# A change to a kernel

A Trainium2 kernel in raw Bass. Each change is traced through the code before it is run; then its result is given, and at the end why.

## The inputs

From the reference program:

~~~python
D_MODEL = 1024
BATCH = 1
SEQ = 512
DEPTH = 2
MLA_HEADS = 8
MLA_NOPE = 64
MLA_ROPE = 32
MLA_V = 64
MLA_Q_RANK = 768
MLA_KV_RANK = 256
DSA_HEADS = 4
DSA_DIM = 64
IDX_HEADS = 8
IDX_DIM = 32
DSA_TOPK_MAX = 256
RET_HEADS = 4
RET_DK = 64
RET_DV = 64
RET_CHUNK = 128
D_FF = 4 * D_MODEL
ROPE_THETA = 10000.0
EPS = 1e-6
Q_BLOCK = 128
MIX_WIDTH = MLA_HEADS * MLA_V + DSA_HEADS * DSA_DIM + RET_HEADS * RET_DV
MLA_COLS = (MLA_Q_RANK, MLA_KV_RANK, MLA_ROPE)
DSA_COLS = (DSA_HEADS * DSA_DIM, DSA_DIM, DSA_DIM, IDX_HEADS * IDX_DIM, IDX_DIM, IDX_HEADS)
RET_COLS = (RET_HEADS * RET_DK, RET_HEADS * RET_DK, RET_HEADS * RET_DV, RET_HEADS * RET_DV)
SPLITS = MLA_COLS + DSA_COLS + RET_COLS
IN_WIDTH = sum(SPLITS)
HEAD_DIM = 64
N_GDN = 6
N_NSA = 6
N_NSA_KV = 2
NSA_REP = N_NSA // N_NSA_KV
N_SB = 4
D_GDN = N_GDN * HEAD_DIM
D_NSA = N_NSA * HEAD_DIM
D_NSA_KV = N_NSA_KV * HEAD_DIM
D_SB = N_SB * HEAD_DIM
D_MIX = D_GDN + D_NSA + D_SB
GDN_CONV = 4
GDN_CHUNK = 64
def setup_inputs(seed=0):
    out = dict(first_inputs(seed))
    for name, value in second_inputs(seed + 1).items():
        if name != "x":
            out[name + "_2"] = value
    return out
def setup_inputs(seed=0):
    import zlib
    import numpy as np
    out = dict(_drawn_inputs(seed))
    spreads = {}
    factors = {'g_q': 6.91,
     'ln_mix_2': 4.99,
     'gdn_norm_2': 25.567,
     'nsa_pe_k_2': 8.0,
     'nsa_norm_2': 64.0,
     'sb_norm_2': 64.0,
     'ln_ffn_2': 7.472,
     'ln_ple_2': 64.0,
     'ple_norm_2': 185.747,
     'ln_final_2': 169.628,
     'nsa_pe_v_2': 8.0}
    for name, (base, spread) in spreads.items():
        noise = np.random.default_rng([zlib.crc32(name.encode()), seed]).standard_normal(out[name].shape)
        drawn = base * np.exp(spread * noise) if base else spread * noise
        out[name] = jnp.asarray(drawn.astype(out[name].dtype))
    for name, factor in factors.items():
        out[name] = (out[name] * factor).astype(out[name].dtype)
    return out
~~~

## The kernel

This version passes the check below. Parts that the changes do not touch are left out, as marked.

~~~python
import math
from contextlib import ExitStack, contextmanager
import numpy as np
import concourse.bass as bass
from concourse import mybir
from concourse.alu_op_type import AluOpType as ALU
F32 = mybir.dt.float32
F32R = mybir.dt.float32r
I32 = mybir.dt.int32
ACT = mybir.ActivationFunctionType
AX = mybir.AxisListType
P = 128
SEQ = 512
TT = SEQ // P
DM = 1024
DEPTH = 2
# ... lines 17 to 20 left out
MLA_H, MLA_NOPE, MLA_ROPE, MLA_V = 8, 64, 32, 64
MLA_QK = MLA_NOPE + MLA_ROPE
Q_RANK, KV_RANK = 768, 256
DSA_H, DSA_D, IDX_H, IDX_D = 4, 64, 8, 32
# ... lines 25 to 31 left out
A_AK = A_AQ + DSA_H * DSA_D
# ... lines 33 to 42 left out
HD = 64
GDN_H, NSA_H, NSA_G, SB_H = 6, 6, 2, 4
# ... lines 45 to 47 left out
CMP_LEN, CMP_STRIDE, CMP_HIDDEN = 32, 16, 128
N_CMP = (SEQ - CMP_LEN) // CMP_STRIDE + 1
# ... lines 50 to 69 left out
def chunks_of(rows, cols, width=512, deep=4, row0=0, col0=0):
# ... lines 71 to 102 left out
class Core:
    def __init__(self, nc, ctx):
        self.nc, self.ctx, self.old = nc, ctx, []
        self.n_stage = 0
        self.ps = ctx.enter_context(nc.psum_tensor("ps", [P, 8, BANK], F32))
# ... lines 108 to 112 left out
    def sb(self, name, shape, dt=F32):
        return self.ctx.enter_context(self.nc.sbuf_tensor(name, shape, dt))
    @contextmanager
    def stage(self, name, *signals):
        nc = self.nc
        self.n_stage += 1
        sems = [nc.alloc_semaphore(name=f"{name}{self.n_stage}_{s}") for s in signals]
        with nc.Block() as block:
            yield (block, *sems)
        for s in sems:
            nc.sync.sem_clear(s)
        for s in self.old:
            nc.release_semaphore(s)
        self.old = sems
    def banks(self, t):
        return self.ps[:, t, :]
# ... lines 129 to 162 left out
    def __init__(self, core, ctx, name, n_chunks, hi_made, lo_made, gain=None):
# ... lines 164 to 207 left out
    (sh, sl), (mh, ml) = stationary, moving
    nc.tensor.matmul(bank, sh, mh, start=start, stop=False)
    nc.tensor.matmul(bank, sh, ml, start=False, stop=False)
    return nc.tensor.matmul(bank, sl, mh, start=False, stop=stop)
def norm_transpose(c, name, src, groups, gain, half, hl, load=None):
    nc = c.nc
    G = len(groups)
    with ExitStack() as ctx:
        sb = lambda n, s: ctx.enter_context(nc.sbuf_tensor(name + n, s, F32))
# ... lines 217 to 270 left out
def gemm_tokens(c, name, aT, k_tiles, n_chunks, out, add=None, k0=0):
# ... lines 272 to 349 left out
    def __init__(self, nc, qT, qhl, n, order=None):
        self.nc, self.qT, self.qhl, self.n, self.order = nc, qT, qhl, n, order
# ... lines 352 to 358 left out
def transpose_tiles(c, name, jobs, also_pool=None, also_act=None, first_dve=None, wait_source=None, by_dve=None):
# ... lines 360 to 448 left out
def relu_squared_gemm(c, name, hl, F, u):
    nc = c.nc
    per_chunk, deep = 4, DM // P // 4
    with ExitStack() as ctx:
        r = ctx.enter_context(nc.sbuf_tensor(name + "r", [P, 4, SEQ], F32))
        y = ctx.enter_context(nc.sbuf_tensor(name + "y", [P, 4, SEQ], F32))
        with c.stage(name, "hi", "lo", "filled", "relu_done", "squared", "his", "los") as (
# ... lines 456 to 481 left out
            def _(act):
# ... lines 483 to 500 left out
                nc.scalar.copy(u[:, 0, F - 1, :], y[:, (F - 1) % 4, :]).then_inc(his, 1)
# ... lines 502 to 523 left out
class TokenSplit:
    def __init__(self, c, hl, src, turned, his, los):
        self.c, self.hl, self.src = c, hl, src
        self.turned, self.his, self.los = turned, his, los
    def turn(self, t):
        for k in range(8):
            ins = self.c.nc.tensor.transpose(self.c.ps[:, 2 * t + k // 4, (k % 4) * P:(k % 4 + 1) * P],
                                             self.src(t, k), self.c.ident)
            if k % 4 == 3:
                ins.then_inc(self.turned, 1)
    def views(self, t, b):
        bank = self.c.banks(2 * t + b).rearrange("p (k n) -> p k n", n=P)
        part = lambda half: self.hl[:, half, 4 * b:4 * b + 4, t * P:(t + 1) * P]
        return bank, part(0), part(1)
    def high(self, act, t):
        for b in range(2):
            bank, hi, _ = self.views(t, b)
            act.wait_ge(self.turned, 2 * t + b + 1)
            self.c.nc.scalar.copy(hi, bank).then_inc(self.his, 1)
# ... lines 543 to 551 left out
class ResidualNorm:
    def __init__(self, c, w, parts, aT, k0, x, split, sems, free, ready, scaled=None):
        self.c, self.w, self.parts, self.aT, self.k0, self.x, self.split = c, w, parts, aT, k0, x, split
        self.filled, self.added, self.squares, self.meaned, self.rooted, self.rows = sems
# ... lines 556 to 605 left out
    def scale(self, dve, t):
        dve.wait_ge(self.rooted, t + 1)
        if t >= 2:
            dve.wait_ge(self.split.turned, 2 * t - 2)
# ... lines 610 to 687 left out
        self.bank = bank or (lambda n, t: (n % 2) * TT + t)
# ... lines 689 to 747 left out
    sb = sin.unsqueeze(2).broadcast_to(shape)
# ... lines 749 to 760 left out
class IndexSearch:
    def __init__(self, c, rows, qiT, kiT, rel, tmp, score, best, cos, sin, sems):
        self.c, self.rows, self.qiT, self.kiT, self.rel, self.tmp = c, rows, qiT, kiT, rel, tmp
        self.score, self.best, self.cos, self.sin = score, best, cos, sin
        self.roped, self.turned, self.act_kept, self.dve_kept, self.dots, self.rectified, self.summed, self.step = sems
# ... lines 766 to 769 left out
    def mask(self, t):
# ... lines 771 to 774 left out
    def turn(self, pe, banks):
# ... lines 776 to 781 left out
        ins.then_inc(self.turned, 1)
# ... lines 783 to 786 left out
        ins.then_inc(self.turned, 1)
    def keep_queries(self, act, banks):
        act.wait_ge(self.turned, 1)
        self.c.nc.scalar.copy(self.qiT[:, 0, :], self.c.banks(banks[0]))
        self.c.nc.scalar.copy(self.qiT[:, 1, :], self.c.banks(banks[1])).then_inc(self.act_kept, 1)
    def keep_key(self, dve, banks):
        dve.wait_ge(self.turned, 2)
        self.c.nc.vector.tensor_copy(self.kiT, self.c.banks(banks[2])).then_inc(self.dve_kept, 1)
    def dot(self, pe, u, bank):
# ... lines 796 to 802 left out
        self.c.nc.tensor.matmul(self.c.ps[:, bank, 0:(t + 1) * P], self.qiT[b:b + 32, h // 4, t * P:(t + 1) * P],
                                self.kiT[b:b + 32, 0:(t + 1) * P], start=True, stop=True).then_inc(self.dots, 1)
    def rectify(self, act, u, bank):
        t, h = self.units[u]
        nk = (t + 1) * P
        act.wait_ge(self.dots, u + 1)
# ... lines 809 to 857 left out
def projections_a(c, hl, gains, half, proj, q, kcat, cos32, sin32, scratch, score, best, small_loads):
# ... lines 859 to 869 left out
    with ExitStack() as ctx:
        sb = lambda n, s: ctx.enter_context(nc.sbuf_tensor("ain_" + n, s, F32))
        ssq, rstd = sb("ssq", [P, 3 * TT]), sb("rstd", [P, 3 * TT])
        with c.stage("ain", "hi", "lo", "x_turned", "x_his", "x_los", "squares", "meaned", "rooted", "in_filled",
# ... lines 874 to 886 left out
            whole = lambda bank: bank
# ... lines 888 to 908 left out
            def dots_of(pe, n, slot):
                at = 0
                for key, many in dots_in.items():
                    if key == (n, slot):
                        for u in range(at, at + many):
                            bank = dot_at[u][1]
                            if u < 4 or (n == 3 and dot_at[u - 4][0] == 2):
                                first.wait_kept(pe, n - 1, bank % 4)
                            search.dot(pe, u, bank)
                    at += many
# ... lines 919 to 1084 left out
class DeltaGates:
    def __init__(self, c, zab, rows, half, qkv, g, a, e, ea, norm, sq, sems):
        self.c, self.zab, self.rows, self.half, self.qkv, self.g = c, zab, rows, half, qkv, g
# ... lines 1088 to 1090 left out
        W = GDN_H * HD
# ... lines 1092 to 1105 left out
        nc.scalar.activation(self.e, self.e, ACT.Exp, scale=-1.0).then_inc(self.magnitudes, 1)
# ... lines 1107 to 1110 left out
    def decays_made(self, dve):
# ... lines 1112 to 1116 left out
        nc.vector.scalar_tensor_tensor(out=self.a, in0=self.a, scalar=-1.0, in1=self.rowsH(self.ea), op0=ALU.mult,
                                       op1=ALU.mult).then_inc(self.decays, 1)
# ... lines 1119 to 1123 left out
    def cumulate(self, pe, bank):
        nc, n = self.c.nc, TT * GDN_H
        pe.wait_ge(self.decays, 1)
# ... lines 1127 to 1153 left out
    def total(self, dve, t):
        dve.wait_ge(self.squared, t + 1)
        self.c.nc.vector.tensor_reduce(self.norm[:, t, :], self.sq[:, t % 2, :].rearrange("p (h d) -> p h d", d=HD),
                                       AX.X, ALU.add).then_inc(self.summed, 1)
# ... lines 1158 to 1164 left out
    def scale(self, dve):
        nc, H = self.c.nc, GDN_H
# ... lines 1167 to 1172 left out
        nc.vector.tensor_tensor(self.q4, self.q4, wide(self.norm[:, :, 0:H]), ALU.mult).then_inc(self.normed, 1)
        nc.vector.tensor_tensor(self.k4, self.k4, wide(self.norm[:, :, H:]), ALU.mult).then_inc(self.normed, 1)
        nc.vector.tensor_tensor(self.v4, self.v4, wide(self.g["beta"]), ALU.mult).then_inc(self.normed, 1)
def projections_b(c, hl, cols, rows, half, proj, zab, qkv, g, sT, scratch, cos, sin, pos_i, small_loads):
# ... lines 1177 to 1186 left out
    with ExitStack() as ctx:
        sb = lambda n, s: ctx.enter_context(nc.sbuf_tensor("bin_" + n, s, F32))
# ... lines 1189 to 1191 left out
        with c.stage("bin", "hi", "lo", "meaned", "rooted", "rows", "x_turned", "x_his", "x_los",
# ... lines 1193 to 1207 left out
            whole = lambda bank: bank
# ... lines 1209 to 1275 left out
            def keep_turned_act(act, f):
                act.wait_ge(c_turned, f + 1)
                nc.scalar.copy(*turned_view(f)).then_inc(c_act, 1)
# ... lines 1279 to 1483 left out
class ReluSquared:
# ... lines 1485 to 1507 left out
    def high(self, act, f):
        act.wait_ge(self.squared, self.base + f + 1)
        self.c.nc.scalar.copy(self.u[:, 0, f, :], self.y[:, f % 4, :]).then_inc(self.his, 1)
# ... lines 1511 to 1548 left out
def out_and_feed_forward(c, mix, hl, gain, half, u, r, y):
# ... lines 1550 to 1552 left out
    with ExitStack() as ctx:
        sb = lambda n, s: ctx.enter_context(nc.sbuf_tensor("aff_" + n, s, F32))
        ssq, rstd, junk = sb("ssq", [P, TT, 2]), sb("rstd", [P, TT, 1]), sb("junk", [P, BANK])
        xn = y[:].rearrange("p f s -> p (f s)").rearrange("p (b n) -> p b n", b=2)
        with c.stage("aff", "hi", "lo", "mix_turned", "mix_his", "mix_los", "out_filled", "out_added", "squares",
# ... lines 1558 to 1566 left out
            pair = lambda j, n: [list(range(j, j + n)), list(range(j + n, j + 2 * n))]
# ... lines 1568 to 1632 left out
class ConvGate:
# ... lines 1634 to 1666 left out
        cw, a, bank = self.weight(f), self.acc[:, (self.all + f) % 4, :], self.c.banks(f % 8)
# ... lines 1668 to 1688 left out
    def high(self, act, m):
        act.wait_ge(self.timed, self.base + m + 1)
        self.c.nc.scalar.copy(self.u[:, 0, m, :], self.silus[:, m, :]).then_inc(self.his, 1)
# ... lines 1692 to 1721 left out
class LayerTail:
# ... lines 1723 to 1737 left out
    def high_p(self, act):
        for k in range(2):
            act.wait_ge(self.p_turned, k + 1)
            self.c.nc.scalar.copy(self.pT[:, 0, k, :], self.c.banks(k)).then_inc(self.p_his, 1)
# ... lines 1742 to 1880 left out
def out_and_conv_feed_forward(c, mix, hl, cols, rows, half, p_dram, u, acc, silus, ple, pT, ple_row,
# ... lines 1882 to 1885 left out
    with ExitStack() as ctx:
        sb = lambda n, s: ctx.enter_context(nc.sbuf_tensor("bff_" + n, s, F32))
# ... lines 1888 to 1893 left out
        with c.stage("bff", "hi", "lo", "mix_turned", "mix_his", "mix_los", "out_filled", "out_added", "squares",
# ... lines 1895 to 1910 left out
            pair = lambda j, n: [list(range(j, j + n)), list(range(j + n, j + 2 * n))]
# ... lines 1912 to 2009 left out
    sb = sin.unsqueeze(2).broadcast_to(shape)
# ... lines 2011 to 2020 left out
    def __init__(self, scores, values, mask, out, gate=None):
        self.scores, self.values, self.mask, self.out, self.gate = scores, values, mask, out, gate
def softmax_attention(c, name, pairs, place, meanwhile=None, beside=None, ready=None):
# ... lines 2024 to 2029 left out
    with ExitStack() as ctx:
        sb = lambda n, s: ctx.enter_context(nc.sbuf_tensor(name + n, s, F32))
# ... lines 2032 to 2037 left out
        with c.stage(name, "placed", "scores", "maxed", "probs", "turned", "probsT", "lastT", "outs", "lifted", "returned",
                     "kept", "step", "pool_step", "beside_done") as (
                block, placed, scores, maxed, probs, turned, probsT, lastT, outs, lifted, returned, kept, step_sem,
# ... lines 2041 to 2048 left out
            def _(pe):
                for i in range(U + 6):
                    if i < U:
# ... lines 2052 to 2057 left out
                        ident, mask = pairs[h // 2].mask(t)
# ... lines 2059 to 2063 left out
                    if 0 <= u < U:
# ... lines 2065 to 2072 left out
                        ins.then_inc(turned, 1)
# ... lines 2074 to 2100 left out
            def _(dve):
                step = Steps(dve, step_sem)
                for i in range(U + 7):
                    if i < U:
                        nk = (units[i][1] + 1) * P
                        dve.wait_ge(scores, i + 1)
                        nc.vector.tensor_reduce(negmax[:, i % 8:i % 8 + 1], c.ps[:, i % 4, 0:nk],
                                                AX.X, ALU.max, negate=True).then_inc(maxed, 1)
# ... lines 2109 to 2111 left out
                    if begins(u):
                        h = units[u][0]
                        dve.wait_ge(turned, u + 1)
# ... lines 2115 to 2125 left out
                    if ends_pair(u):
                        n = units[u][0] // 2
                        pair = pairs[n]
# ... lines 2129 to 2134 left out
                        if pair.gate is None:
                            nc.vector.tensor_tensor(pair.out, o, wide, ALU.mult).then_inc(kept, 1)
                        else:
                            step(nc.vector.tensor_tensor(tmp[:], o, wide, ALU.mult))
                            nc.vector.tensor_tensor(pair.out, pair.out, tmp[:], ALU.add).then_inc(kept, 1)
            @block.scalar
            def _(act):
                for i in range(U + 2):
                    if i < U:
# ... lines 2144 to 2146 left out
                        if i >= 3:
                            act.wait_ge(turned, i - 2)
# ... lines 2149 to 2154 left out
                    if 0 <= u < U and not begins(u):
                        h, t = units[u]
                        act.wait_ge(turned, u + 1)
                        if t == last - 1 and h >= 2:
                            act.wait_ge(outs, h - 1)
                        nc.scalar.copy(kept_of(u), turned_of(u)).then_inc(probsT, 1)
def retention(c, name, qT, kT, v, decay, out, gate, g_ret, var, beside, queries):
    nc = c.nc
    with ExitStack() as ctx:
        sb = lambda n, s: ctx.enter_context(nc.sbuf_tensor(name + n, s, F32))
        inner = sb("inner", [P, RET_H, TT, SEQ])
        sq, warm = sb("sq", [P, RET_H, TT, HD]), sb("warm", [P, 1])
        with c.stage(name, "dots", "inners", "outs", "kept", "step", "squares", "q_his", "q_los") as (
                block, dots, inners, outs, kept, step_sem, squares, q_his, q_los):
            @block.tensor
            def _(pe):
                def dot_pairs(k):
                    pair, j = k // TT, k % TT
                    if k >= 3:
                        pe.wait_ge(inners, 2 * (k - 2))
                    for b in range(2):
                        r = slice(HD * b, HD * (b + 1))
                        nc.tensor.matmul(c.ps[:, 2 * (k % 3) + b, 0:SEQ - j * P],
                                         kT[r, pair, j * P:(j + 1) * P], qT[r, pair, j * P:SEQ],
                                         start=True, stop=True).then_inc(dots, 1)
# ... lines 2180 to 2199 left out
            def _(dve):
                step = Steps(dve, step_sem)
                for i in range(RET_H * TT):
                    pair, j, b = i // (2 * TT), i // 2 % TT, i % 2
                    dve.wait_ge(dots, i + 1)
                    nc.vector.tensor_tensor(inner[:, 2 * pair + b, j, 0:SEQ - j * P],
                                            c.ps[:, 2 * (i // 2 % 3) + b, 0:SEQ - j * P],
                                            decay[:, 2 * pair + b, 0:SEQ - j * P], ALU.mult).then_inc(inners, 1)
# ... lines 2208 to 2220 left out
            def _(act):
# ... lines 2222 to 2225 left out
                for h in range(RET_H):
# ... lines 2227 to 2229 left out
                    nc.scalar.copy(out[:, :, h, :], o).then_inc(kept, 1)
# ... lines 2231 to 2237 left out
def head_norm(c, name, src, heads, gain, dst, half, center=False, gate=None, scratch=None):
    nc = c.nc
    shape = [P, TT, heads, HD]
    with ExitStack() as ctx:
        sb = lambda n, s: ctx.enter_context(nc.sbuf_tensor(name + n, s, F32))
        y, sq = scratch or (sb("y", shape)[:], sb("sq", shape)[:])
        mean, ssq = sb("mean", [P, TT, heads]), sb("ssq", [P, TT, heads])[:]
        with c.stage(name, "summed", "power", "rstd", "step") as (
# ... lines 2246 to 2255 left out
            def _(dve):
# ... lines 2257 to 2264 left out
                nc.vector.tensor_reduce(ssq, sq, AX.X, ALU.add).then_inc(summed, 1)
# ... lines 2266 to 2275 left out
        sb = lambda m, s: ctx.enter_context(c.nc.sbuf_tensor(name + m, s, F32))
# ... lines 2277 to 2311 left out
def conv_gemm(c, name, hl, widths, taps, weight, acc, silu_out, times=None):
# ... lines 2313 to 2318 left out
    with ExitStack() as ctx, c.stage(name, "hi", "lo", "filled", "convolved", "silus", "step", "timed",
# ... lines 2320 to 2380 left out
        def _(act):
            def high(m):
                if m >= 0:
                    act.wait_ge(timed, m + 1)
                    nc.scalar.copy(u[:, 0, m, :], silu_out(m)).then_inc(his, 1)
# ... lines 2386 to 2407 left out
def rows_norm(c, name, src, gain, half, out):
    nc = c.nc
    with ExitStack() as ctx:
        sb = lambda n, s: ctx.enter_context(nc.sbuf_tensor(name + n, s, F32))
        junk, rstd = sb("junk", [P, DM]), sb("rstd", [P, TT])
        with c.stage(name, "squares", "mean", "rooted", "rows") as (block, squares, mean, rooted, rows):
# ... lines 2414 to 2432 left out
class HeadNorm:
# ... lines 2434 to 2439 left out
    def total(self, dve):
        dve.wait_ge(self.squared, 1)
        self.nc.vector.tensor_reduce(self.ssq, self.sq, AX.X, ALU.add).then_inc(self.summed, 1)
    def weigh(self, dve, t):
        dve.wait_ge(self.summed, 1)
        self.nc.vector.tensor_tensor(self.src[:, t], self.src[:, t], self.gain.broadcast_to([P] + self.shape[2:]),
                                     ALU.mult).then_inc(self.squared, 1)
    def root(self, pool):
        pool.wait_ge(self.summed, 1)
        self.nc.gpsimd.tensor_scalar(self.ssq, self.ssq, 1.0 / HD, EPS, ALU.mult, ALU.add).then_inc(self.powered, 1)
        pool.wait_ge(self.powered, 1)
        self.nc.gpsimd.tensor_tensor(self.ssq, self.ssq, self.half[:, 0:1].unsqueeze(2).broadcast_to(self.shape[0:3]),
                                     ALU.pow).then_inc(self.powered, 1)
    def scale(self, dve):
# ... lines 2454 to 2460 stand in the diff
    units = [(s, h) for s in sizes for h in range(H)]
    U, both = len(units), len(units) - H
    sl = [slice(t * P, (t + 1) * P) for t in range(TT)]
    four = lambda m: m.unsqueeze(1).broadcast_to([P, TT, P])
    by4 = lambda a: a.rearrange("p (t n) -> p t n", t=TT)
    W = TT * HD
    low, high = slice(0, HD), slice(HD, P)
# ... lines 2468 to 2478 stand in the diff
        def _(pe):
            def turn(bank, src):
                for t in range(TT):
                    for r in halves:
                        ins = nc.tensor.matmul(ps(bank, t, r), tile(src, t, r), c.ident[r, r], start=True, stop=True)
                return ins
            def turn_start(h):
                pe.wait_ge(started, h + 1)
                if h >= 2:
                    pe.wait_ge(X_kept, h - 1)
                turn(6 + h % 2, XT[:, h, :]).then_inc(turned, 1)
            for h in range(H):
# ... lines 2491 to 2512 stand in the diff
                        pe.wait_ge(X_kept, i + 1)
                    else:
                        pe.wait_ge(X_grown, i - H + 1)
                    if i >= 2:
                        pe.wait_ge(Y_kept, i - 1)
                    else:
                        pe.wait_ge(decays, H)
                        pe.wait_ge(LT_made, H)
                    for t in range(TT):
                        if s < HD:
                            for r in halves:
                                ins = nc.tensor.matmul(ps(i % 2, t, r), LT4[r, h, t, r], tile(X[:, h, :], t, r),
                                                       start=True, stop=True)
                        else:
                            ins = nc.tensor.matmul(ps(i % 2, t, high), LT4[low, h, t, high], tile(X[:, h, :], t, low),
                                                   start=True, stop=True)
                    ins.then_inc(Ys, 1)
                u = i - 2
                if 0 <= u < U:
                    s, h = units[u]
                    pe.wait_ge(Y_kept, u + 1)
                    if u >= 2:
                        pe.wait_ge(masked, u - 1)
                    if u >= H:
                        pe.wait_ge(XT_grown, u - H + 1)
                    for t in range(TT):
                        if s < HD:
                            for r in halves:
                                ins = nc.tensor.matmul(ps(2 + u % 2, t, r), tile(Y[:, u % 4, :], t, r),
                                                       tile(XT[:, h, :], t, r), start=True, stop=True)
                        else:
                            ins = nc.tensor.matmul(ps(2 + u % 2, t, low), tile(Y[:, u % 4, :], t, high),
                                                   tile(XT[:, h, :], t, high), start=True, stop=True)
                    ins.then_inc(Zs, 1)
                m = i - 4
                if 0 <= m < both:
                    pe.wait_ge(masked, m + 1)
                    if m >= 2:
                        pe.wait_ge(X_grown, m - 1)
                    turn(4 + m % 2, M[:, m % 8, :]).then_inc(M_turned, 1)
        @block.scalar
        def _(act):
            def keep_start(h):
# ... lines 2556 to 2562 stand in the diff
                    ins = nc.scalar.activation(dec[:, h % 2, sl[t]], c.ps[:, h % 2, sl[t]], ACT.Exp,
                                               bias=g["minus_g"][:, t, h:h + 1])
# ... lines 2565 to 2573 stand in the diff
                r = slice(0, P) if s < HD else high
                nc.scalar.copy(Y[r, i % 4, :], c.ps[r, i % 2, 0:W]).then_inc(Y_kept, 1)
                if s == HD:
                    act.wait_ge(XT_grown, i - H + 1)
                    for r in halves:
# ... lines 2579 to 2598 stand in the diff
                ins.then_inc(cut, 1)
            for i in range(U + 2):
                if i < U:
                    s, h = units[i]
                    dve.wait_ge(Zs, i + 1)
                    if s == HD:
                        nc.vector.tensor_scalar(whole4[low, h, :, high], by4(c.ps[low, 2 + i % 2, 0:W]), -1.0, None,
                                                ALU.mult).then_inc(masked, 1)
                    else:
                        if i >= 8:
                            dve.wait_ge(XT_grown, i - 7)
                            dve.wait_ge(M_turned, i - 7)
                        nc.vector.tensor_tensor(by4(M[:, i % 8, :]), by4(c.ps[:, 2 + i % 2, 0:W]),
                                                c.cst(f"high{s}").unsqueeze(1).broadcast_to([P, TT, HD]), ALU.mult
                                                ).then_inc(masked, 1)
                m = i - 2
                if 0 <= m < both:
                    h = units[m][1]
                    dve.wait_ge(M_turned, m + 1)
                    if m < H:
                        dve.wait_ge(X_kept, m + 1)
                    else:
                        dve.wait_ge(X_grown, m - H + 1)
                    nc.vector.tensor_tensor(X[:, h, :], X[:, h, :], c.ps[:, 4 + m % 2, 0:W], ALU.add
# ... lines 2623 to 2632 left out
        def _(pool):
            nc.gpsimd.memset(whole4[high, :, :, low], 0.0).then_inc(cleared, 1)
            pool.wait_ge(cleared, 1)
            for i in range(TT):
                fade_keys(pool, i)
            for h in range(H):
                xt = by4(XT[:, h, :])
                pool.wait_ge(cut, h + 1)
                nc.gpsimd.tensor_tensor(xt, xt, c.cst("ident64").unsqueeze(1).broadcast_to([P, TT, HD]), ALU.add
                                        ).then_inc(started, 1)
                if h < TT:
                    fade_keys(pool, TT + h)
            for i, (s, h) in enumerate(units):
                if i == 14:
                    norm.root(pool)
                if 20 <= i < 20 + TT:
                    t = i - 20
                    nc.gpsimd.tensor_tensor(z4[:, t], z4[:, t], z_gain.broadcast_to([P, H, HD]), ALU.mult)
# ... lines 2651 to 2653 left out
                if i >= H:
                    pool.wait_ge(XT_grown, i - H + 1)
                else:
                    pool.wait_ge(started, i + 1)
                nc.gpsimd.tensor_tensor(XT[:, h, :], XT[:, h, :], M[:, i % 8, :], ALU.add).then_inc(XT_grown, 1)
def delta_scan(c, name, g, XT, attnT, qeT, vb, minus_wT, vn, out, z4, half):
    nc = c.nc
    H = GDN_H
    A = H // 2
    sl = [slice(t * P, (t + 1) * P) for t in range(TT)]
    own = lambda h: slice(h * HD, (h + 1) * HD)
    two = lambda pair: slice(pair * P, (pair + 1) * P)
    halves = [(slice(b * HD, (b + 1) * HD), b) for b in range(2)]
    with ExitStack() as ctx:
        sb = lambda n, s: ctx.enter_context(nc.sbuf_tensor(name + n, s, F32))
        S, faded = sb("S", [P, 2, A, P]), sb("faded", [P, A, HD])
        sq, ssq = sb("sq", [P, 2, H, HD]), sb("ssq", [P, TT, H])
        with c.stage(name, "ws", "ws_kept", "news", "news_kept", "outs", "outs_kept", "grown", "states", "cleared",
# ... lines 2672 to 2717 left out
            def _(act):
                for pair in range(A):
                    act.wait_ge(ws, pair + 1)
                    nc.scalar.mul(minus_wT[:, pair, :], c.banks(pair), -1.0).then_inc(ws_kept, 1)
                for t in range(TT):
# ... lines 2723 to 2727 left out
                    nc.scalar.copy(out[:, t], o).then_inc(outs_kept, 1)
# ... lines 2729 to 2731 left out
            def _(pool):
                nc.gpsimd.memset(S[:], 0.0).then_inc(cleared, 1)
                for t in range(TT):
# ... lines 2735 to 2738 left out
                    nc.gpsimd.tensor_tensor(ssq[:, t, :], ssq[:, t, :], half[:, 0:H], ALU.pow).then_inc(powered, 1)
                    if t < TT - 1:
                        pool.wait_ge(powered, 2 * t + 2)
                        pool.wait_ge(outs_kept, t + 1)
                        nc.gpsimd.tensor_tensor(out[:, t], out[:, t], wide(t), ALU.mult).then_inc(scaled, 1)
                        pool.wait_ge(scaled, t + 1)
                        nc.gpsimd.tensor_tensor(out[:, t], out[:, t], z4[:, t], ALU.mult)
            @block.vector
            def _(dve):
                by_pair = g["etot"].rearrange("p t (a b) -> p t a b", b=2)
                def total(t):
                    dve.wait_ge(squared, t + 1)
                    nc.vector.tensor_reduce(ssq[:, t, :], sq[:, t % 2], AX.X, ALU.add).then_inc(summed, 1)
                dve.wait_ge(cleared, 1)
                for t in range(TT):
# ... lines 2754 to 2756 left out
                    nc.vector.tensor_copy(vn[:, t % 2, :], c.ps[:, (3, 6)[t % 2], 0:H * HD]).then_inc(news_kept, 1)
                    if t >= 1:
                        total(t - 1)
                    if t == TT - 1:
# ... lines 2761 to 2763 left out
                        nc.vector.tensor_tensor(last, last, z4[:, t], ALU.mult).then_inc(gated, 1)
# ... lines 2765 to 2786 left out
def turned_and_compressed(c, name, turns, pads, w2, pe_tiles, kv2T, qT, queries, gates, out, mask_product):
# ... lines 2788 to 2791 left out
    H, G, N = NSA_H, NSA_G, N_CMP
# ... lines 2793 to 2798 left out
    A, NW = H // 2, 32
    score_at = lambda a: (5 + a // 2, a % 2 * TT * 2 * NW)
    with ExitStack() as ctx:
        sb = lambda n, s: ctx.enter_context(nc.sbuf_tensor(name + n, s, F32))
# ... lines 2803 to 2809 left out
        with c.stage(name, "turned", "act_kept", "dve_kept", "pe_here", "biased", "silus", "small", "small_kept",
                     "scores", "step", "centred", "exps", "masked", "p_turned", "p_kept", "outs", "outs_kept", "padded", "q_his", "q_los") as (
                block, turned, act_kept, dve_kept, pe_here, biased, silus, small, small_kept, scores, step_sem, centred,
# ... lines 2813 to 2836 left out
            def _(pe):
                def turn(i):
# ... lines 2839 to 2849 left out
                    ins.then_inc(turned, 1)
# ... lines 2851 to 2915 left out
            def _(act):
                def keep(i):
                    act.wait_ge(turned, i + 1)
# ... lines 2919 to 2926 left out
                def silu(i):
                    act.wait_ge(c.chunk_used, first + i + 1)
                    nc.scalar.copy(bias[:, i:i + 1], hid_ps[i][:, 0, NB - 1:NB]).then_inc(biased, 1)
# ... lines 2930 to 2951 left out
                for a in range(A):
                    act.wait_ge(p_turned, a + 1)
                    nc.scalar.copy(pT[:, a, :], c.ps[0:2 * NW, 5 + a % 2, :]).then_inc(p_kept, 1)
            @block.vector
            def _(dve):
                step = Steps(dve, step_sem)
                def keep(i):
                    dve.wait_ge(turned, i + 1)
# ... lines 2960 to 3037 left out
def stick_breaking(c, name, qT, kT, v, out, other):
# ... lines 3039 to 3041 left out
    with ExitStack() as ctx:
        sb = lambda n, s: ctx.enter_context(nc.sbuf_tensor(name + n, s, F32))
# ... lines 3044 to 3051 left out
        with c.stage(name, "squared", "summed", "powered", "hidden", "dots", "masked", "act_step", "logs", "softs", "suffix", "sums", "joined", "weights",
# ... lines 3053 to 3055 left out
            def _(pe):
                for i in range(U + 8):
                    if i < U:
                        h, j = units[i]
                        b, pair = HD * (h % 2), h // 2
                        if i >= 4:
                            pe.wait_ge(masked, i - 3)
                        nc.tensor.matmul(c.ps[:, i % 4, 0:SEQ - j * P], kT[b:b + HD, pair, j * P:(j + 1) * P],
                                         qT[b:b + HD, pair, j * P:], start=True, stop=True).then_inc(dots, 1)
# ... lines 3065 to 3127 left out
            def _(dve):
                nc.vector.tensor_copy(hide[:, 0:P], c.cst("strictT")).then_inc(hidden, 1)
                nc.vector.memset(hide[:, P:], 0.0).then_inc(hidden, 1)
                dve.wait_ge(hidden, 2)
                for i in range(U + 3):
                    if i < U:
                        w = SEQ - units[i][1] * P
                        dve.wait_ge(dots, i + 1)
# ... lines 3136 to 3158 left out
                    if 4 <= i < 4 + TT:
                        t = i - 4
                        dve.wait_ge(squared, t + 1)
                        nc.vector.tensor_reduce(ssq[:, t], sq[:, t], AX.X, ALU.add).then_inc(summed, 1)
# ... lines 3163 to 3243 left out
def first_block(c, d, cst, layers=DEPTH):
# ... lines 3245 to 3254 left out
    with nc.Fori(0, layers) as l, ExitStack() as ctx:
        sb = lambda n, s: ctx.enter_context(nc.sbuf_tensor("a_" + n, s, F32))
# ... lines 3257 to 3263 left out
        with ExitStack() as ctx2, ExitStack() as right:
# ... lines 3265 to 3271 left out
            with ExitStack() as ctx3:
                sb3 = lambda n, s: ctx3.enter_context(nc.sbuf_tensor("a_" + n, s, F32))
# ... lines 3274 to 3278 left out
                kT, qT = sb3("kT", [P, MLA_H, SEQ]), sb3("qT", [P, MLA_H, SEQ])
# ... lines 3280 to 3284 left out
                jobs = [(lambda t, h=h: kcat[:, t, h, :], MLA_QK, kT[0:MLA_QK, h, :], 1.0) for h in range(MLA_H)]
                jobs += [(lambda t, h=h: q4[:, t, h, :], MLA_QK, qT[0:MLA_QK, h, :], mla_scale) for h in range(MLA_H)]
                def rounded(act):
                    nc.scalar.copy(ident_m[:], c.ident)
                    nc.scalar.copy(causal_m[:], c.causal)
# ... lines 3290 to 3297 left out
                def centre_values(dve, done, i):
                    rv = heads(A_RV, RET_H, RET_D)
                    if i == 8:
                        nc.vector.tensor_reduce(vsum[:], rv, AX.X, ALU.add).then_inc(done, 1)
# ... lines 3302 to 3315 left out
            with ExitStack() as ctx3:
                sb3 = lambda n, s: ctx3.enter_context(nc.sbuf_tensor("a_" + n, s, F32))
                sb3r = lambda n, s: ctx3.enter_context(nc.sbuf_tensor("a_" + n, s, F32R))
                qbT, qbhl = sb3("qbT", [P, 2, SEQ]), sb3r("qbhl", [P, 2, 2, SEQ])
                kbhi, kblo = sb3r("kbhi", [P, SEQ]), sb3r("kblo", [P, 2, SEQ])
                identr = sb3r("identr", [P, P])
# ... lines 3322 to 3325 left out
                jobs = [(lambda t: (proj[:, t, A_AK:A_AK + DSA_D],) * 2, P, SplitKeys(kbhi[:], kblo), 1.0)]
# ... lines 3327 to 3377 left out
def second_block(c, d, cst, pos_i, layers=DEPTH):
# ... lines 3379 to 3382 left out
    c.cst = cst
    half = cst("half")
    with ExitStack() as ctx0:
# ... lines 3386 to 3388 left out
        with nc.Fori(0, layers) as l, ExitStack() as ctx:
            sb = lambda n, s: ctx.enter_context(nc.sbuf_tensor("b_" + n, s, F32))
# ... lines 3391 to 3398 left out
            with ExitStack() as left, ExitStack() as right:
                mix = left.enter_context(nc.sbuf_tensor("b_mix", [P, TT, DM], F32))
                with ExitStack() as mid:
                    sbm = lambda n, s: mid.enter_context(nc.sbuf_tensor("b_" + n, s, F32))
                    zab, qkv = sbm("zab", [P, TT, B_ZAB]), sbm("qkv", [P, TT, GDN_QKV])
                    g = {n: sbm("g_" + n, [P, TT, GDN_H])[:] for n in ("beta", "gcum", "minus_g", "eg", "el", "etot")}
                    with ExitStack() as inner:
                        proj = inner.enter_context(nc.sbuf_tensor("b_proj", [P, TT, B_ATT], F32))
# ... lines 3407 to 3415 left out
                with ExitStack() as last:
                    sb1 = lambda n, s, dt=F32: last.enter_context(nc.sbuf_tensor("b_" + n, s, dt))
# ... lines 3418 to 3420 left out
                with ExitStack() as last:
                    sb1 = lambda n, s, dt=F32: last.enter_context(nc.sbuf_tensor("b_" + n, s, dt))
# ... lines 3423 to 3432 left out
def attentions(c, proj, mix, rows, cols, half):
# ... lines 3434 to 3439 left out
    with ExitStack() as ctx:
        sb = lambda n, s: ctx.enter_context(nc.sbuf_tensor("b_" + n, s, F32))
        sqT, skT = sb("sqT", [P, SB_H // 2, SEQ]), sb("skT", [P, SB_H // 2, SEQ])
        with ExitStack() as ctx1:
            sb1 = lambda n, s: ctx1.enter_context(nc.sbuf_tensor("b_" + n, s, F32))
            sb1r = lambda n, s: ctx1.enter_context(nc.sbuf_tensor("b_" + n, s, F32R))
            qT = sb1("qT", [P, NSA_H // 2, SEQ])
# ... lines 3447 to 3449 left out
            mask_product = sb1r("identr", [P, P]), sb1r("causalr", [P, P])
            queries = QuerySplit(nc, qT, qhl, NSA_H, [h for n in range(NSA_R) for h in (n, n + NSA_R)])
            with ExitStack() as ctx2:
# ... lines 3453 to 3457 left out
                turns += [(once(B_NQ + i * P), qT[:, i, :], HD ** -0.5) for i in range(NSA_H // 2)]
# ... lines 3459 to 3463 left out
                turned_and_compressed(c, "cmp", turns, pads, cols["w2"], cols["pe"], kv2T, qT, queries, gates, out4,
# ... lines 3465 to 3479 left out
                              out4[:, :, n::NSA_R, :], gates[:, :, (i + 1) * NSA_H + n:(i + 2) * NSA_H:NSA_R])
                for i, k in enumerate((B_KS, B_KW)) for n in range(NSA_R)], spread_values,
                beside=lambda dve, done, i: queries.low(dve, done, order[2 + i // 4]) if i in (0, 4, 8, 12) else None,
                ready=lambda pe, done, h: pe.wait_ge(done, h - 1) if 2 <= h < NSA_H else None)
        stick_breaking(c, "stick", sqT, skT, proj[:, :, B_SV:B_SV + SB_H * HD], out_s,
                       (out_n, rows["nsa_norm"], half))
def gated_delta(c, mix, zab, qkv, g, rows, half):
    nc = c.nc
    W = GDN_H * HD
    shape = [P, TT, GDN_H, HD]
    wide = lambda s: s.unsqueeze(3).broadcast_to(shape)
# ... lines 3491 to 3502 stand in the diff
            jobs += [(lambda t, s=src, i=i: s[:, t, i * P:(i + 1) * P], P, dst[:, i, :], 1.0) for i in range(W // P)]
        def wait_scaled(pe, i, made):
            if i >= 6:
                pe.wait_ge(made, 1 if i < 9 else 2)
        def scaled(dve, made):
            nc.vector.tensor_tensor(as4(g["kb"]), k4, wide(g["beta"]), ALU.mult).then_inc(made, 1)
            nc.vector.tensor_tensor(as4(g["qe"]), q4, wide(g["eg"]), ALU.mult).then_inc(made, 1)
        g["beg"] = sb("beg", [P, TT, GDN_H])[:]
        def faded(pool, made):
            nc.gpsimd.tensor_tensor(g["beg"], g["beta"], g["eg"], ALU.mult)
        def fade_keys(pool, i):
# ... lines 3514 to 3520 stand in the diff
        z4 = zab[:, :, 0:W].rearrange("p t (h d) -> p t h d", d=HD)
        out4 = mix[:, :, 0:W].rearrange("p t (h d) -> p t h d", d=HD)
        o_s = W + NSA_H * HD
        out_s = mix[:, :, o_s:o_s + SB_H * HD].rearrange("p t (h d) -> p t h d", d=HD)
# ... lines 3525 to 3531 stand in the diff
        vn = hT[:, 3:5, :].rearrange("p a s -> p (a s)")[:, 0:2 * W].rearrange("p (a n) -> p a n", a=2)
        delta_scan(c, "dscan", g, XT, attnT, qeT, qkv[:, :, 2 * W:3 * W], hT[:, 0:3, :], vn, out4, z4, half)
def program(nc, d, out):
    ctx = ExitStack()
    (_, where_a), (_, where_b) = shape_constants()
    width = lambda w: max(b for _, b in w.values())
    with ctx:
        c = Core(nc, ctx)
        pos = c.sb("pos_i", [P, TT], I32)
        for which, where in (("a", where_a), ("b", where_b)):
            with nc.sbuf_tensor("const_" + which, [P, width(where)], F32) as ct:
                cst = lambda n, ct=ct, where=where: ct[:, where[n][0]:where[n][1]]
                c.ident, c.causal, c.cst = cst("ident"), cst("causal"), cst
                with c.stage("load_" + which, "arrived") as (block, arrived):
# ... lines 3546 to 3553 left out
                if which == "a":
                    first_block(c, d, cst)
                else:
                    second_block(c, d, cst, pos[:])
                gain = c.ring[:, 0, 0:DM]
                with c.stage("final_" + which, "arrived") as (block, arrived):
# ... lines 3560 to 3564 left out
                rows_norm(c, "final" + which, c.x, gain, cst("half"), c.x)
        with c.stage("store", "stored") as (block, stored):
# ... lines 3567 to 3570 left out
def laid_out(inputs):
# ... lines 3572 to 3594 left out
    for name in dict.fromkeys(n for n, _ in B_WEIGHTS):
        d["b_" + name] = chunks(parts[name], plan_of(B_WEIGHTS, name))
    pair = lambda v: v.reshape(DEPTH, CMP_LEN // 2, P).transpose(0, 2, 1)
    d["b_cols"] = np.concatenate(
        [column(a["ln_mix_2"]), column(a["ln_ffn_2"]), column(a["ln_ple_2"]), taps(a["gdn_conv_2"]),
         taps(a["ffn_conv_2"]), pair(a["nsa_pe_k_2"]), pair(a["nsa_pe_v_2"]), a["nsa_cmp_k_w2_2"],
# ... lines 3601 to 3618 left out
~~~

## The check

Each version is built for the chip and then run in the instruction-level simulator with its race detector on. The run must end, and the outputs must be finite and agree with the reference within bounds. A version can fail by a data race, a semaphore race, a deadlock, NaN or inf, wrong values, a read of memory that it has not written, or a refusal by the build. The simulator fills memory that was never written with NaN and refuses most reads of bytes that still belong to an earlier tile. The race detector takes semaphore waits and drains, with what follows from them, as order. Queue order serves between TensorE's matmuls and transposes, except in the row-tile case below; on another engine it does not order a compute instruction's write after an earlier compute instruction's read, whatever the distance. It also counts as data races, when nothing orders them, two engines on one PSUM bank and 32-partition quadrant, reads included; two matmuls from different row tiles of one tiling mode into one bank and quadrant; and two Pool instructions in which different Q7 cores both read or both write the same 16 partitions, the cores being counted from each operand's start partition. A wait on an engine's compute instruction covers its earlier compute instructions. Most reads of SBUF or PSUM bytes last written under another tensor's name are refused, padding included.

## Change 1, to the kernel above

~~~diff
--- before.py
+++ after.py
@@ -2454,7 +2454,7 @@
         dve.wait_ge(self.powered, 2)
         dve.wait_ge(self.squared, 1 + TT)
         self.nc.vector.tensor_tensor(self.src, self.src, self.ssq.unsqueeze(3).broadcast_to(self.shape), ALU.mult)
-def delta_inverse(c, name, g, kT, kbT, qT, LT, attnT, dec, X, XT, whole, Y, M, norm_of, z4, z_gain, fade_keys):
+def delta_inverse(c, name, g, kT, kqT, mask, LT, attnT, dec, X, XT, whole, Y, M, norm_of, z4, z_gain, fade_keys):
     nc = c.nc
     H = GDN_H
     sizes = [2, 4, 8, 16, 32, 64]
@@ -2468,11 +2468,12 @@
     halves = (low, high)
     ps = lambda bank, t, r: c.ps[r, bank, t * HD:(t + 1) * HD]
     tile = lambda a, t, r: a[r, t * HD:(t + 1) * HD]
+    dots_of = lambda h: c.ps[:, 2 + 2 * (h % 2):4 + 2 * (h % 2), :].rearrange("p b (t k n) -> p (b t) k n", t=2, k=2)
     LT4, whole4 = (a.rearrange("p h (t n) -> p h t n", t=TT) for a in (LT, whole))
-    with c.stage(name, "rows", "row_masked", "decays", "dots", "decayed", "LT_made", "cleared", "cut", "started", "turned",
+    with c.stage(name, "rows", "decays", "dots", "decayed", "LT_made", "cleared", "cut", "started", "turned",
                  "X_kept", "Ys", "Y_kept", "Zs", "masked", "XT_grown", "M_turned", "X_grown", "squared", "summed",
                  "powered") as (
-            block, rows, row_masked, decays, dots, decayed, LT_made, cleared, cut, started, turned, X_kept, Ys, Y_kept,
+            block, rows, decays, dots, decayed, LT_made, cleared, cut, started, turned, X_kept, Ys, Y_kept,
             Zs, masked, XT_grown, M_turned, X_grown, *norm_sems):
         norm = norm_of(norm_sems)
         @block.tensor
@@ -2491,22 +2492,23 @@
                 b, pair = HD * (h % 2), h // 2
                 if h >= 2:
                     pe.wait_ge(decays, h - 1)
+                nc.tensor.matmul(c.banks(h % 2), mask[0], four(mask[1]), start=True, stop=False)
                 for t in range(TT):
                     ins = nc.tensor.matmul(c.ps[:, h % 2, sl[t]], g["gcum"][:, t, h:h + 1].broadcast_to([P, P]),
-                                           c.ident, start=True, stop=True)
+                                           c.ident, start=False, stop=(t == TT - 1))
                 ins.then_inc(rows, 1)
                 if h >= 2:
                     pe.wait_ge(LT_made, h - 1)
-                for bank, rhs in ((2, kbT), (4, qT)):
-                    for t in range(TT):
-                        ins = nc.tensor.matmul(c.ps[:, bank + h % 2, sl[t]], kT[b:b + HD, pair, sl[t]],
-                                               rhs[b:b + HD, pair, sl[t]], start=True, stop=True)
+                for t in range(TT):
+                    ins = nc.tensor.matmul(c.ps[:, 2 + 2 * (h % 2) + t // 2, t % 2 * 2 * P:(t % 2 + 1) * 2 * P],
+                                           kT[b:b + HD, pair, sl[t]], kqT[b:b + HD, :, pair, sl[t]],
+                                           start=True, stop=True)
                 ins.then_inc(dots, 1)
                 if h >= 3:
                     turn_start(h - 3)
-            for h in range(H - 3, H):
-                turn_start(h)
             for i in range(U + 4):
+                if i < 3:
+                    turn_start(H - 3 + i)
                 if i < U:
                     s, h = units[i]
                     if i < H:
@@ -2556,7 +2558,7 @@
                 act.wait_ge(turned, h + 1)
                 nc.scalar.copy(X[:, h, :], c.ps[:, 6 + h % 2, 0:W]).then_inc(X_kept, 1)
             for h in range(H):
-                act.wait_ge(row_masked, h + 1)
+                act.wait_ge(rows, h + 1)
                 if h >= 2:
                     act.wait_ge(decayed, h - 1)
                 for t in range(TT):
@@ -2565,9 +2567,9 @@
                 ins.then_inc(decays, 1)
                 if h >= 3:
                     keep_start(h - 3)
-            for h in range(H - 3, H):
-                keep_start(h)
             for i, (s, h) in enumerate(units):
+                if i < 3:
+                    keep_start(H - 3 + i)
                 act.wait_ge(Ys, i + 1)
                 if i >= 4:
                     act.wait_ge(Zs, i - 3)
@@ -2579,20 +2581,13 @@
                         nc.scalar.copy(whole4[r, h, :, r], by4(XT[r, h, :]))
         @block.vector
         def _(dve):
-            def mask_rows(h):
-                dve.wait_ge(rows, h + 1)
-                r = by4(c.banks(h % 2))
-                nc.vector.tensor_tensor(r, r, four(c.cst("inclT")), ALU.add).then_inc(row_masked, 1)
-            mask_rows(0)
             for h in range(H):
-                if h + 1 < H:
-                    mask_rows(h + 1)
                 dve.wait_ge(decays, h + 1)
                 dve.wait_ge(dots, h + 1)
-                d = dec[:, h % 2, :]
-                nc.vector.tensor_tensor(LT[:, h, :], c.banks(2 + h % 2), d, ALU.mult).then_inc(decayed, 1)
-                nc.vector.tensor_tensor(attnT[:, h, :], c.banks(4 + h % 2), d, ALU.mult).then_inc(LT_made, 1)
-                dve.wait_ge(LT_made, h + 1)
+                d, dot = by4(dec[:, h % 2, :]), dots_of(h)
+                nc.vector.tensor_tensor(by4(LT[:, h, :]), dot[:, :, 0, :], d, ALU.mult).then_inc(decayed, 1)
+                nc.vector.tensor_tensor(by4(attnT[:, h, :]), dot[:, :, 1, :], d, ALU.mult).then_inc(LT_made, 1)
+                dve.wait_ge(decayed, h + 1)
                 for r in halves:
                     ins = nc.vector.tensor_tensor(by4(XT[r, h, :]), LT4[r, h, :, r],
                                                   c.cst("high1")[r].unsqueeze(1).broadcast_to([HD, TT, HD]), ALU.mult)
@@ -3491,12 +3486,14 @@
     as4 = lambda s: s.rearrange("p t (h d) -> p t h d", d=HD)
     with ExitStack() as ctx:
         sb = lambda n, s: ctx.enter_context(nc.sbuf_tensor("b_" + n, s, F32))
-        work, hT = sb("work", [P, 24, SEQ]), sb("work2", [P, 8, SEQ])
+        work, hT = sb("work", [P, 24, SEQ]), sb("work2", [P, 11, SEQ])
         g["kbe"], g["kel"] = sb("kbe", [P, TT, W])[:], sb("kel", [P, TT, W])[:]
         qeT = sb("qeT", [P, GDN_H // 2, SEQ])
         token_major = lambda i: work[:, i:i + 3, :].rearrange("p a s -> p (a s)").rearrange("p (t n) -> p t n", t=TT)
         g["kb"], g["qe"] = token_major(12), token_major(15)
-        kT, kbT, dec, qT = hT[:, 0:3, :], hT[:, 3:6, :], hT[:, 6:8, :], sb("dqT", [P, 3, SEQ])
+        kT, kqT, dec = hT[:, 0:3, :], hT[:, 3:9, :].rearrange("p (b a) s -> p b a s", b=2), hT[:, 9:11, :]
+        kbT, qT = kqT[:, 0], kqT[:, 1]
+        identr, maskr = (ctx.enter_context(nc.sbuf_tensor("b_" + n, [P, P], F32R)) for n in ("identr2", "maskr"))
         q4, k4 = as4(qkv[:, :, 0:W]), as4(qkv[:, :, W:2 * W])
         jobs = []
         for src, dst in ((qkv[:, :, W:2 * W], kT), (qkv[:, :, 0:W], qT), (g["kb"], kbT), (g["qe"], qeT)):
@@ -3514,7 +3511,10 @@
             dst, by, t = (("kel", "el"), ("kbe", "beg"))[i // TT] + (i % TT,)
             nc.gpsimd.tensor_tensor(as4(g[dst])[:, t], k4[:, t],
                                     g[by][:, t].unsqueeze(2).broadcast_to([P, GDN_H, HD]), ALU.mult)
-        transpose_tiles(c, "deltaT", jobs, faded, None, scaled, wait_scaled, (2, 5, 8))
+        def rounded(act):
+            nc.scalar.copy(identr[:], c.ident)
+            nc.scalar.copy(maskr[:], c.cst("inclT"))
+        transpose_tiles(c, "deltaT", jobs, faded, rounded, scaled, wait_scaled, (2, 5, 8))
         LT, attnT, XT = (work[:, 6 * i:6 * i + 6, :] for i in (0, 1, 3))
         packed = lambda a, n: a.rearrange("p a s -> p (a s)").rearrange("p (a n) -> p a n", a=n)
         half_X, half_XT = packed(work[:, 12:15, :], GDN_H), packed(work[:, 15:18, :], GDN_H)
@@ -3525,7 +3525,7 @@
         with ExitStack() as ctx1:
             sb1 = lambda n, s: ctx1.enter_context(nc.sbuf_tensor("b_" + n, s, F32))
             sq, ssq = sb1("sbsq", [P, TT, SB_H, HD])[:], sb1("sbssq", [P, TT, SB_H])[:]
-            delta_inverse(c, "dinv", g, kT, kbT, qT, LT, attnT, dec, half_X, half_XT, XT,
+            delta_inverse(c, "dinv", g, kT, kqT, (identr[:], maskr[:]), LT, attnT, dec, half_X, half_XT, XT,
                           packed(hT[:, 0:2, :], 4), packed(hT[:, 2:6, :], 8),
                           lambda sems: HeadNorm(nc, out_s, rows["sb_norm"].unsqueeze(1), half, sq, ssq, sems), z4,
                           rows["gdn_norm"].unsqueeze(1), fade_keys)
~~~

### Trace

1. Hunks in order.
 - `delta_inverse` takes `kqT, mask` in place of `kbT, qT`.
 - A view `dots_of(h)` covers banks 2,3 for even h and 4,5 for odd h. Semaphore `row_masked` is removed.
 - PE: a mask matmul into bank h%2 opens the row group, and the four `gcum` matmuls use start=False. The dots become four matmuls of 256 columns each. The last three `turn_start` calls move into the unit loop at i = 0..2.
 - ACT: the wait on `row_masked` becomes a wait on `rows`. The last three `keep_start` calls move into the unit loop.
 - DVE: `mask_rows` is removed. The LT and attnT products read `dots_of`. The wait before the cut changes from `LT_made` to `decayed`.
 - Buffers: `work2` has 11 slots, with kT 0:3, kbT 3:6, qT 6:9 and dec 9:11. `dqT` is gone. `identr2` and `maskr` are new F32R tensors, filled by ACT in `deltaT`.
 - The call passes the new arguments.

2. Layout. `hT[:, 3:9, :]` split with b=2 gives index 0 = slots 3:6 and index 1 = slots 6:9, so `kbT` and `qT` are written by the transpose jobs under the name `work2`. Y is slots 0:2 (4 x 256 floats = 1024) and M is slots 2:6 (2048 floats). Both overlap kT and kbT. The first Y write waits `Ys >= 1` and the first M write waits `Zs >= 1`. Both PE instructions follow every dot on the PE queue, and a wait on a compute instruction covers the engine's earlier compute instructions. `vn` (3:5) and `minus_wT` (0:3) stay clear of dec. Space: +6144 B for `work2`, -6144 B for `dqT`, +1024 B for the two constants; growth is 1 KiB per partition.

3. New constants. `rounded` writes `identr[:]` and `maskr[:]` on ACT in stage `deltaT`, and the block ends before `dinv` begins. Both are F32R tensors written as such and read by one matmul under their own names. Who writes them is settled.

4. Row group. For h=0, `matmul(c.banks(0), mask[0], four(mask[1]), start=True, stop=False)` covers 512 columns of bank 0. Four matmuls with start=False then add `gcum` at columns 0, 128, 256 and 384. By the Trainium skill's PSUM page, the first clears the bank's bits and sets them on all columns, so each later one accumulates once. The result is mask + row, the same sum the DVE made. The value of `inclT` is on an omitted line; it must be finite for a product with an identity.

5. Dots. For h=0: t=0 goes to bank 2 columns 0:256, t=1 to bank 2 columns 256:512, t=2 and t=3 to bank 3. For h=1: banks 4 and 5. `dots_of` index (b t), k=0 selects the kb product and k=1 the q product, matching `kqT[b:b+HD, :, pair, sl[t]]`. Reuse by h=2 waits `LT_made >= 1`, the attnT product of h=0, which is the second and last DVE reader of banks 2,3. That order holds. At h=5 the wait is `LT_made >= 4`, which is h=3. Row tiles alternate 0 and 64 with h, but neighbouring heads use different banks.

6. Removed DVE wait. The cut reads `LT4[r, h, :, r]`, written by the LT product that increments `decayed`. `dve.wait_ge(decayed, h + 1)` covers exactly that product. The cut does not read attnT, so this closes.

7. Moved starts. PE at i=0 runs `turn_start(3)`, which needs started 4 and X_kept 2; ACT supplies X_kept 2 at h=4. ACT at i=0 runs `keep_start(3)` on turned 4, then waits Ys 1. PE at i=1 needs X_kept 3, supplied by ACT at h=5. PE at i=2 needs X_kept 4, supplied by ACT at i=0. Ys(3) needs X_kept 4 as well. No cycle appears. Banks 6 and 7 are guarded by `X_kept >= h-1`.

8. PSUM banks 0,1 in the decay loop. PE rewrites bank 0 at h=2 after `decays >= 1`, the ACT exponentials of h=0. No DVE access to these banks remains. This is ordered.

9. The `dec` buffer, two slots. ACT at head h writes `dec[:, h % 2, sl[t]]`. DVE at head h reads it twice: LT (increments `decayed`), then attnT (increments `LT_made`). Question: at h=2, what orders ACT's overwrite of slot 0 after attnT(0) has read it?
 - Direct waits on ACT now: `act.wait_ge(rows, 3)` and `act.wait_ge(decayed, 1)`.
 - `decayed` reaches 1 when LT(0) completes. attnT(0) comes after LT(0) on DVE, so this wait does not cover it.
 - Before the change ACT waited `row_masked >= 3`. `mask_rows(2)` stood on DVE at the head of iteration 1, behind attnT(0), and so covered it. That cover left with the block.

10. Indirect paths to attnT(0) for the same write. `rows` 3 comes from PE at h=2 after `decays >= 1` only; `LT_made >= 1` is waited on after that increment, before the dots. PE's earlier work is rows and dots of h=0,1, with no DVE wait at all. ACT's earlier iterations 0 and 1 contain no `keep_start`, since it begins at h=3. So no path exists at h=2.

11. A later trip. At h=4 ACT waits `rows >= 5` and `decayed >= 3` (LT(2)). PE before rows(4) waited `LT_made >= 2` for dots(3), covering attnT(1). ACT's `keep_start(0)` at h=3 needs turned 1, hence started 1 and cut 1, covering DVE through head 0 only. attnT(2), which reads slot 0, stays unordered. At h=5 the same holds for attnT(3). The hole recurs at h = 2..5.

12. Weight. The step 9 pair is an ACT write of SBUF against a DVE read of the same bytes, with nothing between them in any chain of waits. The detector goes by waits, so it is met on every schedule in the first delta inverse. The unseen value of `inclT` and the matmuls' differing operand ranks are only possibilities beside it. The forecast is a data race on `dec` in `work2`, slots 9 and 10.

Verdict before the run: it fails with a data race (chance of passing: 5 in 100).

### Result

The version failed with a data race.

~~~text
RaceCondition: Single-core race (core 0)
WRITE(b_work2) without proper synchronization with prior op READ(b_work2) which is DVE instruction #1616, but this WRITE is only synchronized with DVE instructions through #1615.
Prior Instruction I-12131 : DVE TensorTensor out=[dt.float32@b_work_set+3072:[[12288, 128], [1, 512]]] in=[dt.float32@ps_set+1152:[[4096, 128], [256, 4], [1, 128]], dt.float32@b_work2_set+4608:[[5632, 128], [1, 512]]] op=AluOpType.mult  update:S[dinv17_LT_made]++1
Current Instruction I-11970 : ACT Activation wait:S[dinv17_decayed]>=1 out=[dt.float32@b_work2_set+4608:[[5632, 128], [1, 128]]] in=[dt.float32@ps_set:[[4096, 128], [1, 128]], dt.float32@b_g_minus_g_set+2:[[24, 128], [1, 1]], 1, 0] func=ActivationFunctionType.Exp 
~~~

## Trying a fix

Step 9 found this. The message's read is `attnT(0)`: `ps_set+1152` is bank 2's k=1 half. Its `dec` slot, +4608, is 9 × 512. ACT overwrites it after `dinv17_decayed>=1`, reaching #1615 but not #1616. ACT must count `LT_made`, which `attnT` increments last.

~~~diff
--- before.py
+++ after.py
@@ -2561,5 +2561,5 @@
                 act.wait_ge(rows, h + 1)
                 if h >= 2:
-                    act.wait_ge(decayed, h - 1)
+                    act.wait_ge(LT_made, h - 1)
                 for t in range(TT):
                     ins = nc.scalar.activation(dec[:, h % 2, sl[t]], c.ps[:, h % 2, sl[t]], ACT.Exp,
~~~

At head h, `LT_made >= h - 1` covers both products of head h-2, the last readers of that `dec` slot, for h = 2 to 5. No cycle arises: those products need only `decays` and `dots` of h-2, supplied earlier. Semaphores and space are unchanged. The remaining risks are faults the race hid, chiefly the mask matmul in F32R opening a group that F32 matmuls continue, and likely a finite `inclT`. These weigh less than the closed fault. Chance of passing: 88 in 100.

The patched version passed the check.

The pass confirms that the race is gone and shows no second fault; the patched version was not run on a chip. The patch cures the fault; the one overlap that it takes away, the exponentials of h beside `attnT` of h-2, is the race itself. One slip: "bank 2's k=1 half" is only where the read starts, since its `[256, 4]` pattern takes k = 1 of banks 2 and 3. No other printed place needs mending.

## Why change 1 failed

The rule that decides is the check's: a wait on an engine's compute instruction covers that instruction and the engine's earlier compute instructions, never a later one. Before the change ACT's wait for `row_masked` protected the slot, since `mask_rows(h)` stood on DVE behind `attnT` of h-2. The Trainium skill's architecture overview calls unsynchronised access by independent engines a real hazard, so a chip is exposed as well; wrong numbers there were not run.

The trace in hindsight. The forecast was right, by the real cause; steps 9 and 10 decided it.

Recounting finds two slips, neither of which touches the verdict. Step 2 says that `Y` and `M` both overlap `kT` and `kbT`, but `Y` (slots 0:2) overlaps `kT` alone, and only `M` (slots 2:6) overlaps both. Step 11 says that `keep_start(0)` covers DVE "through head 0 only", but PE raises `turned` 1 after its wait for `LT_made` 2, so that wait covers `attnT(1)` as well; `attnT(2)` still stays unordered.

Step 11's repeats at h = 3, 4 and 5 follow from the code, but the message shows only h = 2. Step 4 left the value of `inclT` open because its definition is left out, and step 12 left the matmuls' differing operand ranks open. The patched version keeps both unchanged, so its pass settles both for this check.

To carry over. When a change removes an engine's intermediate step and redirects the waiter to an earlier semaphore, list every buffer the old wait protected through queue position. For each reused slot, check that the remaining waits, with what follows from them, cover its last reader on every engine that reads it, not just its first.
